# Tail of the expert layer: tile 0 summed from an fp32r hi/lo split, tile 2's residual formed on TensorE

A Trainium2 kernel in raw Bass, reviewed for correctness before it was run.

## The reference

~~~python
import math
import jax, jax.numpy as jnp
from jax import lax
import numpy as np
D_MODEL = 2048
BATCH = 1
SEQ = 128
DEPTH = 1
DEC_BATCH = 1
DEC_SEQ = 512
PAST_LEN = 128
GRID_W = 64
D_RNN = 1024
RNN_BLOCKS = 8
RNN_BS = D_RNN // RNN_BLOCKS
CONV_W = 4
CONV_LEFT = 2
LRU_C = 8.0
N_HEADS = 8
HD = 64
VD = 2 * HD
QK_W = N_HEADS * 2 * HD
ATT_W = N_HEADS * VD
Q_BLOCK = 128
ROPE_BASE = 10000.0
ROPE_AXIS_DIM = HD // 2
N_EXPERTS = 16
D_EXPERT = 1024
EC_FACTOR = 2
EPS = 1e-6
IN_COLS = 2 * D_RNN + 2 * QK_W + ATT_W + 2 * D_MODEL
SPLITS = (D_RNN, 2 * D_RNN, 2 * D_RNN + QK_W, 2 * D_RNN + 2 * QK_W, 2 * D_RNN + 2 * QK_W + ATT_W)
kernel_name = 'hybrid_diffusion_rglru_diffattn_ec'
def rmsnorm(x, g):
    xf = x.astype(jnp.float32)
    r = xf * lax.rsqrt(jnp.mean(xf * xf, axis=-1, keepdims=True) + EPS)
    return (r * g.astype(jnp.float32)).astype(x.dtype)
def modulation(cvec, w_mod, b_mod):
    m = jax.nn.silu(cvec) @ w_mod + b_mod
    return m[..., None, :]
def centred_conv(x, w, b):
    n = x.shape[1]
    xp = jnp.pad(x, ((0, 0), (CONV_LEFT, CONV_W - 1 - CONV_LEFT), (0, 0)))
    out = xp[:, 0:n] * w[0]
    for tap in range(1, CONV_W):
        out = out + xp[:, tap:tap + n] * w[tap]
    return out + b
def block_diag(x, w, b):
    B, n, C = x.shape
    xb = x.reshape(B, n, RNN_BLOCKS, RNN_BS)
    y = jnp.einsum('bnki,kij->bnkj', xb, w.astype(x.dtype))
    return y.reshape(B, n, C) + b.astype(x.dtype)
def _lin_comb(left, right):
    a1, b1 = left
    a2, b2 = right
    return a1 * a2, a2 * b1 + b2
def rglru_bidir(xc, wr, br, wi, bi, lam, h0):
    xf = xc.astype(jnp.float32)
    ys = []
    finals = []
    for d, rev in ((0, False), (1, True)):
        r = jax.nn.sigmoid(block_diag(xf, wr[d], br[d]))
        i = jax.nn.sigmoid(block_diag(xf, wi[d], bi[d]))
        log_a = -LRU_C * r * jax.nn.softplus(-lam[d].astype(jnp.float32))
        a = jnp.exp(log_a)
        bterm = jnp.sqrt(-jnp.expm1(2.0 * log_a)) * (i * xf)
        ca, cb = lax.associative_scan(_lin_comb, (a, bterm), reverse=rev, axis=1)
        h = ca * h0[:, d, None, :].astype(jnp.float32) + cb
        ys.append(h)
        finals.append(h[:, 0] if rev else h[:, -1])
    y = ys[0] + ys[1]
    return y.astype(xc.dtype), jnp.stack(finals, axis=1)
def axial_rope(n):
    rows = n // GRID_W
    row = jnp.repeat(jnp.arange(rows), GRID_W).astype(jnp.float32)
    col = jnp.tile(jnp.arange(GRID_W), rows).astype(jnp.float32)
    inv = ROPE_BASE ** (-jnp.arange(0, ROPE_AXIS_DIM, 2, dtype=jnp.float32) / ROPE_AXIS_DIM)
    ang = jnp.concatenate([row[:, None] * inv, col[:, None] * inv], axis=-1)
    return jnp.cos(ang), jnp.sin(ang)
def apply_rope(x, cos, sin):
    cos = cos[None, :, None, None, :].astype(x.dtype)
    sin = sin[None, :, None, None, :].astype(x.dtype)
    x1 = x[..., :HD // 2]
    x2 = x[..., HD // 2:]
    return jnp.concatenate([x1 * cos - x2 * sin, x2 * cos + x1 * sin], axis=-1)
def diff_attn(q, k, v, lam):
    s = jnp.einsum('bqhcd,bkhcd->bhcqk', q, k).astype(jnp.float32) * (HD ** -0.5)
    p = jax.nn.softmax(s, axis=-1)
    pd = p[:, :, 0] - lam * p[:, :, 1]
    return jnp.einsum('bhqk,bkhd->bqhd', pd.astype(v.dtype), v)
def blocked_diff_attn(q, k, v, lam):
    B, n = q.shape[0], q.shape[1]
    nb = n // Q_BLOCK
    qb = q.reshape(B, nb, Q_BLOCK, N_HEADS, 2, HD).swapaxes(0, 1)
    ob = lax.map(lambda qi: diff_attn(qi, k, v, lam), qb)
    return ob.swapaxes(0, 1).reshape(B, n, N_HEADS, VD)
def token_mixer(h, lp, layer_idx, h0, ctx_k, ctx_v, rope):
    B, n, _ = h.shape
    proj = h @ lp['w_in']
    xr, gr, q, k, v, gates = jnp.split(proj, SPLITS, axis=-1)
    xc = centred_conv(xr, lp['conv_w'], lp['conv_b'])
    y, h_fin = rglru_bidir(xc, lp['lru_wr'], lp['lru_br'], lp['lru_wi'], lp['lru_bi'], lp['lru_lam'], h0)
    out_a = (y * jax.nn.gelu(gr)) @ lp['w_a_out']
    q = q.reshape(B, n, N_HEADS, 2, HD)
    k = k.reshape(B, n, N_HEADS, 2, HD)
    v = v.reshape(B, n, N_HEADS, VD)
    lam_init = 0.8 - 0.6 * math.exp(-0.3 * layer_idx)
    lam = (jnp.exp(jnp.sum(lp['lam_q1'].astype(jnp.float32) * lp['lam_k1'].astype(jnp.float32)))
           - jnp.exp(jnp.sum(lp['lam_q2'].astype(jnp.float32) * lp['lam_k2'].astype(jnp.float32)))
           + lam_init)
    if ctx_k is None:
        o = diff_attn(q, k, v, lam)
    else:
        q = apply_rope(q, *rope)
        k = apply_rope(k, *rope)
        k_all = jnp.concatenate([ctx_k.astype(k.dtype), k], axis=1)
        v_all = jnp.concatenate([ctx_v.astype(v.dtype), v], axis=1)
        o = blocked_diff_attn(q, k_all, v_all, lam)
    o = rmsnorm(o, lp['g_sub']) * (1.0 - lam_init)
    out_b = o.reshape(B, n, ATT_W) @ lp['w_b_out']
    ga, gb = jnp.split(jax.nn.sigmoid(gates), 2, axis=-1)
    out = (ga * out_a + gb * out_b) @ lp['w_o']
    return out, k.reshape(B, n, N_HEADS, 2 * HD), v, h_fin
def expert_choice_ffn(h, w_router, w_gate, w_up, w_down):
    B, n, D = h.shape
    cap = EC_FACTOR * n // N_EXPERTS
    aff = jax.nn.softmax((h @ w_router).astype(jnp.float32), axis=-1)
    vals, idx = lax.top_k(aff.swapaxes(1, 2), cap)
    xs = jax.vmap(lambda hb, ib: hb[ib])(h, idx)
    hid = jax.nn.silu(jnp.einsum('becd,edf->becf', xs, w_gate)) * jnp.einsum('becd,edf->becf', xs, w_up)
    ye = jnp.einsum('becf,efd->becd', hid, w_down) * vals[..., None].astype(h.dtype)
    return jax.vmap(lambda ib, yb: jnp.zeros((n, D), yb.dtype).at[ib.reshape(-1)].add(yb.reshape(-1, D)))(idx, ye)
def trunk_layer(x, mod, lp, layer_idx, h0, ctx_k, ctx_v, rope):
    sh1, sc1, g1, sh2, sc2, g2 = jnp.split(mod, 6, axis=-1)
    h = rmsnorm(x, lp['g_pre1']) * (1 + sc1) + sh1
    t, k, v, h_fin = token_mixer(h, lp, layer_idx, h0, ctx_k, ctx_v, rope)
    x = x + g1 * rmsnorm(t, lp['g_post1'])
    h = rmsnorm(x, lp['g_pre2']) * (1 + sc2) + sh2
    f = expert_choice_ffn(h, lp['w_router'], lp['w_e_gate'], lp['w_e_up'], lp['w_e_down'])
    x = x + g2 * rmsnorm(f, lp['g_post2'])
    return x, k, v, h_fin
def setup_inputs(seed: int = 0) -> dict:
    key = jax.random.key(seed)
    ks = jax.random.split(key, 40)
    f32 = jnp.float32
    def nrm(i, shape, scale):
        return jax.random.normal(ks[i], shape, f32) * scale
    u = jax.random.uniform(ks[39], (DEPTH, 2, D_RNN), f32, 0.9, 0.999)
    return {
        'x_prompt': nrm(0, (BATCH, SEQ, D_MODEL), 1.0),
        'x_sample': nrm(1, (DEC_BATCH, DEC_SEQ, D_MODEL), 1.0),
        'cache_k': nrm(2, (DEC_BATCH, DEPTH, PAST_LEN, N_HEADS, 2 * HD), 1.0),
        'cache_v': nrm(3, (DEC_BATCH, DEPTH, PAST_LEN, N_HEADS, VD), 1.0),
        'state_rnn': nrm(4, (DEC_BATCH, DEPTH, 2, D_RNN), 0.5),
        'c': nrm(5, (DEC_BATCH, D_MODEL), 1.0),
        'c_ctx': nrm(6, (D_MODEL,), 1.0),
        'w_mod': nrm(7, (DEPTH, D_MODEL, 6 * D_MODEL), 0.5 * D_MODEL ** -0.5),
        'b_mod': nrm(8, (DEPTH, 6 * D_MODEL), 0.01),
        'g_pre1': 1.0 + nrm(9, (DEPTH, D_MODEL), 0.05),
        'g_post1': 1.0 + nrm(10, (DEPTH, D_MODEL), 0.05),
        'g_pre2': 1.0 + nrm(11, (DEPTH, D_MODEL), 0.05),
        'g_post2': 1.0 + nrm(12, (DEPTH, D_MODEL), 0.05),
        'w_in': nrm(13, (DEPTH, D_MODEL, IN_COLS), D_MODEL ** -0.5),
        'conv_w': nrm(14, (DEPTH, CONV_W, D_RNN), 0.5),
        'conv_b': nrm(15, (DEPTH, D_RNN), 0.01),
        'lru_wr': nrm(16, (DEPTH, 2, RNN_BLOCKS, RNN_BS, RNN_BS), RNN_BS ** -0.5),
        'lru_br': nrm(17, (DEPTH, 2, D_RNN), 0.01),
        'lru_wi': nrm(18, (DEPTH, 2, RNN_BLOCKS, RNN_BS, RNN_BS), RNN_BS ** -0.5),
        'lru_bi': nrm(19, (DEPTH, 2, D_RNN), 0.01),
        'lru_lam': jnp.log(u) - jnp.log1p(-u),
        'lam_q1': nrm(20, (DEPTH, HD), 0.1),
        'lam_k1': nrm(21, (DEPTH, HD), 0.1),
        'lam_q2': nrm(22, (DEPTH, HD), 0.1),
        'lam_k2': nrm(23, (DEPTH, HD), 0.1),
        'g_sub': 1.0 + nrm(24, (DEPTH, VD), 0.05),
        'w_a_out': nrm(25, (DEPTH, D_RNN, D_MODEL), D_RNN ** -0.5),
        'w_b_out': nrm(26, (DEPTH, ATT_W, D_MODEL), ATT_W ** -0.5),
        'w_o': nrm(27, (DEPTH, D_MODEL, D_MODEL), D_MODEL ** -0.5),
        'w_router': nrm(28, (DEPTH, D_MODEL, N_EXPERTS), D_MODEL ** -0.5),
        'w_e_gate': nrm(29, (DEPTH, N_EXPERTS, D_MODEL, D_EXPERT), D_MODEL ** -0.5),
        'w_e_up': nrm(30, (DEPTH, N_EXPERTS, D_MODEL, D_EXPERT), D_MODEL ** -0.5),
        'w_e_down': nrm(31, (DEPTH, N_EXPERTS, D_EXPERT, D_MODEL), D_EXPERT ** -0.5),
    }
def reference(x_prompt, x_sample, cache_k, cache_v, state_rnn, c, c_ctx, w_mod, b_mod,
              g_pre1, g_post1, g_pre2, g_post2, w_in, conv_w, conv_b, lru_wr, lru_br,
              lru_wi, lru_bi, lru_lam, lam_q1, lam_k1, lam_q2, lam_k2, g_sub, w_a_out,
              w_b_out, w_o, w_router, w_e_gate, w_e_up, w_e_down):
    n_lat = x_sample.shape[1]
    rope = axial_rope(n_lat)
    B_ctx = x_prompt.shape[0]
    B_dec = x_sample.shape[0]
    L_past = cache_k.shape[2]
    xp = x_prompt
    xs = x_sample
    ks_out, vs_out, st_out = [], [], []
    for l in range(DEPTH):
        lp = {
            'g_pre1': g_pre1[l], 'g_post1': g_post1[l], 'g_pre2': g_pre2[l], 'g_post2': g_post2[l],
            'w_in': w_in[l], 'conv_w': conv_w[l], 'conv_b': conv_b[l],
            'lru_wr': lru_wr[l], 'lru_br': lru_br[l], 'lru_wi': lru_wi[l], 'lru_bi': lru_bi[l],
            'lru_lam': lru_lam[l], 'lam_q1': lam_q1[l], 'lam_k1': lam_k1[l],
            'lam_q2': lam_q2[l], 'lam_k2': lam_k2[l], 'g_sub': g_sub[l],
            'w_a_out': w_a_out[l], 'w_b_out': w_b_out[l], 'w_o': w_o[l],
            'w_router': w_router[l], 'w_e_gate': w_e_gate[l], 'w_e_up': w_e_up[l], 'w_e_down': w_e_down[l],
        }
        mod_ctx = modulation(c_ctx[None, :], w_mod[l], b_mod[l])
        h0_ctx = jnp.zeros((B_ctx, 2, D_RNN), jnp.float32)
        xp, k_c, v_c, h_c = trunk_layer(xp, mod_ctx, lp, l, h0_ctx, None, None, None)
        ks_out.append(k_c)
        vs_out.append(v_c)
        st_out.append(h_c.astype(state_rnn.dtype))
        mod_lat = modulation(c, w_mod[l], b_mod[l])
        ctx_k = cache_k[:, l].reshape(B_dec, L_past, N_HEADS, 2, HD)
        ctx_v = cache_v[:, l]
        xs, _, _, _ = trunk_layer(xs, mod_lat, lp, l, state_rnn[:, l], ctx_k, ctx_v, rope)
    new_cache_k = jnp.stack(ks_out, axis=1)
    new_cache_v = jnp.stack(vs_out, axis=1)
    new_state_rnn = jnp.stack(st_out, axis=1)
    return (xp, xs, new_cache_k, new_cache_v, new_state_rnn)
_drawn_inputs = setup_inputs
def setup_inputs(seed=0):
    import zlib
    import numpy as np
    out = dict(_drawn_inputs(seed))
    spreads = {}
    factors = {'g_post2': 4.088,
     'lru_br': 27.709,
     'lru_bi': 6.016,
     'lam_q1': 57.784,
     'lam_k1': 25.704,
     'lam_q2': 5.114,
     'lam_k2': 64.0,
     'g_sub': 3.523}
    for name, (base, spread) in spreads.items():
        noise = np.random.default_rng([zlib.crc32(name.encode()), seed]).standard_normal(out[name].shape)
        drawn = base * np.exp(spread * noise) if base else spread * noise
        out[name] = __import__('jax').numpy.asarray(drawn.astype(out[name].dtype))
    for name, factor in factors.items():
        out[name] = (out[name] * factor).astype(out[name].dtype)
    return out
~~~

## The kernel before

This version passed the check below.

Parts that the change does not touch are left out, as marked.

~~~python
from contextlib import ExitStack
import numpy as np
import concourse.bass as bass
from concourse import mybir
F32 = mybir.dt.float32
F32R = mybir.dt.float32r
U32 = mybir.dt.uint32
ALU = mybir.AluOpType
ACT = mybir.ActivationFunctionType
AX = mybir.AxisListType
P = 128
D = 2048
N_LAT, N_CTX = 512, 128
N_TOK = N_LAT + N_CTX
TT = N_TOK // P
HALF = N_TOK // 2
KT = D // P
D_RNN = 1024
NB = D_RNN // P
NH, HD = 8, 64
PAST = 128
NKEY = PAST + N_LAT
NE = 16
D_EXP = 1024
CAP_LAT, CAP_CTX = 2 * N_LAT // NE, 2 * N_CTX // NE
CAP = CAP_LAT + CAP_CTX
EPS = 1e-6
ATT_SCALE = HD ** -0.5
LAM_INIT = 0.2
GRID_W = 64
V_COL, GATE_COL = 4096, 5120
NRAW = 4
NHL = 2
INC = 32
NEH = 3
NSLOT = 8
UNITS = 24
QUADS = [8, 2, 8, 8, 4, 8, NE * 6]
Q_MOD, Q_V, Q_IN, Q_GATE, Q_AB, Q_O, Q_EXP = (sum(QUADS[:i]) for i in range(7))
CW, CB, BR, BI, LAM_, H0, NEG = 0, 4, 5, 7, 9, 11, 13
NPRM = 15
N_PAR = 13
PER_HEAD = 48
NMOD = 3
MOD_TILES = (3, 3, 3, 3, 2, 2, 0, 0)
MOD_FROM = [sum(MOD_TILES[:n]) for n in range(8)]
START = [("mod", m) for m in range(8)] + [("v", 0)] + [x for h in range(1, 4) for x in [
    ("mod", 8 * h + m) for m in range(4)] + [("v", h)] + [("mod", 8 * h + m) for m in range(4, 8)]]
MOD_AT = {m: i for i, (what, m) in enumerate(START) if what == "mod"}
V_AT = {m: i for i, (what, m) in enumerate(START) if what == "v"}
assert all(i % NRAW == m for m, i in V_AT.items()) and len(START) == (Q_V + 1) * NRAW
ORDER = (4, 2, 3, 0, 1)
XS_GROUPS = (slice(0, 6), slice(6, 12), slice(12, 16))
# ... lines 54 to 75 left out
def trunk(nc, a, out_ctx, out_lat, out_k, out_v, out_state):
    ctx = ExitStack()
    with ctx:
# ... lines 79 to 88 left out
        def sem(name):
            return ctx.enter_context(nc.semaphore(name))
        def dram(name, shape):
            return nc.dram_tensor(name, shape, F32).ap()
        UB = D * 4
# ... lines 94 to 111 left out
        PLACED = {}
# ... lines 113 to 123 left out
        A = place(s0, [("m_rows", [P, 2, 512], F32), ("spare", [P, 3 * 1024], F32), ("junk0", [P, D], F32),
# ... lines 125 to 145 left out
        C = place(s0, [("rope", [P, 2, N_LAT], F32), ("k_turn", [P, N_LAT], F32), ("q_turn", [P, N_LAT], F32),
# ... lines 147 to 182 left out
        L = place(reg1, [(n, [P, N_TOK], F32) for n in
# ... lines 184 to 186 left out
        G = place(s0 + KT * N_TOK * 4, [("gate", [P, 2, 2, N_TOK], F32), ("mix_b", [P, N_TOK], F32)])
# ... lines 188 to 190 left out
        VL = at("vec_rows2", [P, 2, D], F32, late)
        NA, NB_ = 3 * P, 2 * P
# ... lines 193 to 211 left out
        T = place(s0 + TT * D * 4, [("aff", [P, 16], F32), ("affT", [NE, N_TOK], F32), ("vals", [NE, CAP], F32),
# ... lines 213 to 228 left out
        E = place(eb, [("xs", [P, D], F32), ("ye", [P, D], F32), ("hid", [P, D_EXP], F32)])
# ... lines 230 to 232 left out
        hid_lo = at("hid_lo", [P, 8, P], F32R, late + UB + 192)
        raw2_at = rb + 2 * UB
        assert eb + 20480 + 2 * KT * P * 4 + 8 * P * 4 <= raw2_at and (late + UB + 192 - eb) % (P * 4) == 0
        raw2 = at("raw2", [P, 3, D], F32, raw2_at)
        assert raw2_at + 3 * UB <= rb + KT * N_TOK * 4
        raw3 = at("raw3", [P, D], F32, late)
        junk2 = at("junk2", [P, D], F32, rb)
        gained = at("gained", [P, TT, D], F32, split_at)
        y_split = at("y_split", [P, D], F32R, eb)
        ramp = at("ramp", [P, N_LAT], F32, PLACED["wr"])
        assert PLACED["swr"] == PLACED["wr"] + 1024 and PLACED["sm"] >= PLACED["wr"] + 2048
        sel_tok = at("sel_tok", [P, N_LAT], F32R, late + UB + 192 + 8 * P * 4)
        G2 = at("G2", [P, 2, D], F32, raw_at)
        assert PLACED["idx_e"] + 64 <= late, PLACED["idx_e"] - s0 - TT * UB
        state_rows = at("state_rows", [2 * NB, P], F32, PLACED["affT"])
        ps = ctx.enter_context(nc.psum_tensor("ps", [P, 8, 512], F32))
        d_mod = dram("d_mod", [2, 6 * D])
        d_proj = dram("d_proj", [72 * P, N_TOK])
        d_v = dram("d_v", [N_TOK, D_RNN])
        d_z = dram("d_z", [KT * P, N_TOK])
        d_vec = dram("d_vec", [6, D])
        d_h2 = dram("d_h2", [N_TOK, D])
        d_f = dram("d_f", [N_TOK, D])
        raw_loaded = [sem(f"raw_loaded{i}") for i in range(2 * NRAW)]
        mod_loaded = [sem(f"mod_loaded{i}") for i in range(NMOD)]
# ... lines 258 to 263 left out
        S = {n: sem(n) for n in (
# ... lines 265 to 285 left out
            "hidT_hi", "hidT_lo", "val_set", "ye_ready", "scattered", "g2_loaded",
            "y_out", "passed", "v_free", "turns0_loaded",
            "stage_free", "g_stage_free", "k_new_free", "o_n_free", "ye_free")}
        LATER = {"state_turned": ("rows_turned", 2), "state_row": ("cols_ready", 1), "state_stored": ("c_loaded", 48),
                 "rrows_turned": ("rows3_turned", 8), "bias_in": ("lam_val", 1), "bias_out": ("lam_spread", 1),
                 "swr_ready": ("a1_ready", 4), "o_squared": ("o_sq", NH), "rcols_ready": ("prm_set", NH),
                 "rs1_sum": ("small_dve", 2 + 2 * NH), "rs1_sqrt": ("small_act", 2), "f_sqrt": ("sqrt_x", TT),
                 "y_done": ("x2_ready", TT + 2), "pdT_hi": ("tok_hi", KT), "v_hi": ("mod_summed", 4), "v_lo": ("tok_lo", KT),
                 "qk_hi": ("xt_act", 2 * TT), "qk_lo": ("xt_dve", 2 * TT),
                 "part_taken": ("xt_act", 2 * TT + 2 * NH), "logit_summed": ("xt_dve", 2 * TT + 2 * NH),
                 "y_hi": ("silu_done", NE), "y_lo": ("hidT_lo", 2 * NE), "f_summed": ("hidT_done", 2 * NE),
                 "f_gained": ("val_set", NE), "f_half": ("up_half", NE),
                 "gates_hi": ("row_act", 8), "gates_lo": ("small_dve", 2)}
        for name, (early, _) in LATER.items():
            S[name] = S[early]
        CREDIT = {"mod_used": KT, "m_row_ready": 1, "bank_taken": TT, "v_free": 1, "in_taken": 2, "stage_free": 2,
                  "gate_taken": 2, "g_stage_free": 2, "k_new_free": 1, "o_ready": 1, "o_n_free": 1, "pdT_taken": 1,
                  "mix_done": 2, "ye_ready": 4, "ye_free": 1}
        def give(eng, *names):
            for n in names:
                eng.sem_inc(S[n], CREDIT[n])
        def wait(eng, name, value):
            eng.wait_ge(S[name], value + (LATER[name][1] if name in LATER else CREDIT.get(name, 0)))
        def used(n):
            return 2 * n + 2 * NHL
        def half_of(p):
            return slice(p * 1024, (p + 1) * 1024)
        def gate_slot(j):
            return j % 2
        def split_hi(act, quad, j, fine=False, slot=None):
# ... lines 316 to 319 left out
            for p in range(2 if fine else 1):
                act.wait_ge(halves_used, 2 * u + (p + 1 if fine else 2))
                s = half_of(p) if fine else slice(0, D)
                act.activation(w_hi[:, j % NHL, s], raw[:, slot, s], ACT.Copy).then_inc(hi_ready, 1 if fine else 2)
        def split_lo(dve, quad, j, fine=False, slot=None):
            quad, j = quad + j // NRAW, j % NRAW
            slot = j if slot is None else slot
            u = quad * NRAW + j
            for p in range(2 if fine else 1):
                dve.wait_ge(hi_ready, 2 * u + (p + 1 if fine else 2))
                s = half_of(p) if fine else slice(0, D)
                dve.tensor_tensor(w_lo[:, j % NHL, s], raw[:, slot, s], w_hi[:, j % NHL, s].bitcast(F32),
                                  ALU.subtract).then_inc(lo_ready, 1 if fine else 2)
        F_UNIT = KT + 2
        LAST = NE - 1
        TAIL = (0, 1, 2, TT - 1, 3)
        def f_slot(t):
            return raw_slot(F_UNIT + t)
        def f_loaded(t):
            j = (F_UNIT + t) % NSLOT
            return raw_loaded[j], (Q_EXP * INC if j < NRAW else 0) + (UNITS // NSLOT * NE + 1) * 16
        def unit_left(eng, k):
            eng.wait_ge(lo_ready, 2 * NRAW + 2 * (exp_unit(LAST, k) + 1))
        def raw_slot(k):
# ... lines 344 to 351 left out
        def exp_split_hi(act, e, k):
            first = isinstance(e, int) and e == 0 and k < NEH
            act.wait_ge(raw_loaded[k % NSLOT], exp_loads(e, k))
            act.wait_ge(halves_used, used(Q_EXP * NRAW) if first else 2 * exp_unit(e, k))
            act.activation(we_hi[:, k % NEH, :], raw_slot(k), ACT.Copy).then_inc(hi_ready, 2)
        def exp_split_lo(dve, e, k):
            dve.wait_ge(hi_ready, 2 * exp_unit(e, k) + 2)
# ... lines 359 to 365 left out
        def v_split_hi(act, kq, fine):
            start_loaded(act, V_AT[kq])
            for p in range(2 if fine else 1):
                act.wait_ge(halves_used, 2 * (Q_V * NRAW + kq) + 2)
                s = half_of(p) if fine else slice(0, D)
                act.activation(w_hi[:, kq % NHL, s], raw[:, kq, s], ACT.Copy).then_inc(hi_ready, 1 if fine else 2)
        def z_tile(k):
            if k < 6:
                return (z_a[:, 0, :], z_a[:, 1, :], z_a[:, 2, :], z_b[:, 0, :], z_b[:, 1, :], C["k"][:])[k]
            return zT[:, k, :] if k < KT - 1 else C["o_n"][:]
        def ab_banks(n, br):
            if n < 2:
                return ((slice(4, 6), slice(0, 2)), (slice(6, 8), slice(2, 4)))[n][br]
            return ((slice(4, 6), slice(6, 8)), (slice(0, 2), slice(2, 4)))[n % 2][br]
        def change(eng, k, drained=True):
            if drained:
                eng.drain().then_inc(phase, 1)
# ... lines 383 to 395 left out
        def halves(tile):
            return tile.rearrange("p (a n) -> p a n", a=2)
        def blocks(x):
            return x.rearrange("p (b n) -> p b n", b=4)
        def even_odd(x):
# ... lines 401 to 415 left out
        def _(sp):
            def load(quad, j, parts, lag=NRAW):
                sp.wait_ge(lo_ready, 2 * (quad * NRAW + j + 1) + 2 * (NRAW - lag))
                for dst, src in parts:
                    sp.dma_start(dst, src).then_inc(raw_loaded[j], INC // 2)
            w_mod, w_in = a["w_mod"][0], a["w_in"][0]
            def wide(w, j, kq, c0):
# ... lines 423 to 430 left out
            def start_load(i, parts):
# ... lines 432 to 437 left out
                for dst, src in parts:
                    sp.dma_start(dst, src).then_inc(raw_loaded[i % NRAW], INC // 2)
            for i, (what, n) in enumerate(START):
                if what == "mod":
# ... lines 442 to 546 left out
                expert(e)
            for v in range(2):
                unit_left(sp, KT + v)
                sp.dma_start(G2[:, v, :], row(d_vec[4 + v:5 + v, :])).then_inc(S["g2_loaded"], 16)
            sp.wait_ge(S["scattered"], LAST * 16)
            for t in range(TT - 1):
                unit_left(sp, F_UNIT + t)
                sp.dma_start(f_slot(t), d_f[t * P:(t + 1) * P, :]).then_inc(f_loaded(t)[0], 16)
            wait(sp, "state_row", 1)
            sp.dma_start(out_state[0, 0].rearrange("d (b p) -> (d b) p", p=P), state_rows[:]
                         ).then_inc(S["state_stored"], 16)
            unit_left(sp, F_UNIT + TT - 1)
            sp.wait_ge(S["scattered"], NE * 16)
            sp.dma_start(f_slot(TT - 1), d_f[N_LAT:N_TOK, :]).then_inc(f_loaded(TT - 1)[0], 16)
            for i, t in enumerate(TAIL):
                for p in range(2 if i == TT - 1 else 1):
                    wait(sp, "y_done", i + p + 1)
                    s = half_of(p) if i == TT - 1 else slice(0, D)
                    dst = out_lat[0, t * P:(t + 1) * P, s] if t < TT - 1 else out_ctx[0][:, s]
                    sp.dma_start(dst, gained[:, t, s]).then_inc(S["y_out"], 16)
            sp.wait_ge(S["y_out"], (TT + 1) * 16)
            wait(sp, "state_stored", 16)
        @block.gpsimd
        def _(pool):
            give(pool, "v_free", "stage_free", "g_stage_free", "k_new_free", "o_n_free", "ye_free")
            def plain():
                pool.sem_inc(S["passed"], 1)
            def stored(done, value, free):
                pool.wait_ge(S[done], value)
                pool.sem_inc(S[free], 1)
            def flat(x):
                return x.rearrange("(r p) -> r p", p=P)
# ... lines 579 to 591 left out
            for dst, src in loads:
                pool.dma_start(dst, src).then_inc(par_loaded, 16)
            pool.memset(A["zero"][:], 0.0).then_inc(pool_own, 1)
            pool.wait_ge(pool_own, 1)
# ... lines 596 to 772 left out
        def _(act):
# ... lines 774 to 776 left out
            for dst, src in ((r1[0:16, :], a["c"][0]), (r1[16:32, :], a["c_ctx"])):
                act.dma_start(dst, src.rearrange("(r p) -> r p", p=P)).then_inc(S["c_loaded"], 16)
            act.dma_start(ident[:], a["ident"]).then_inc(S["c_loaded"], 16)
            act.wait_ge(S["const_set"], 1)
            act.activation(misc[:, 4:5], eps_col, ACT.Silu)
# ... lines 782 to 872 left out
            def head(h, final):
# ... lines 874 to 893 left out
                def lru_root(d):
                    act.wait_ge(S["lru_q"], h * 2 + d + 1)
                    act.activation(L[f"lr{d}"][:], L[f"ld{d}"][:], ACT.Sqrt).then_inc(S["lru_sqrt"], 1)
                def exps(qt):
                    act.wait_ge(S["score_max"], h * TT + qt + 1)
# ... lines 899 to 910 left out
                def take_T(qt):
# ... lines 912 to 919 left out
                    else:
                        act.activation(pc_hi[:], ps[:, 4, 0:P], ACT.Copy).then_inc(S["pdT_hi"], 1)
                split_hi(act, Q_GATE + h, 1)
                act.wait_ge(S["prm_set"], h + 1)
# ... lines 924 to 927 left out
                wait(act, "o_n_free", h)
                act.activation(q_hi[:], C["q"][:], ACT.Copy).then_inc(S["qk_hi"], 1)
                act.wait_ge(S["kt_taken"], h * 2 + 2)
                act.activation(k_hi[:], C["k_all"][:], ACT.Copy).then_inc(S["qk_hi"], 1)
                take(0, 1)
                lru_decay(0)
# ... lines 934 to 953 left out
                act.wait_ge(S["v_loaded"], h * 32 + 32)
                act.activation(v_hi[:], C["v"][:], ACT.Copy).then_inc(S["v_hi"], 1)
                split_hi(act, Q_GATE + h, 4)
                take_T(4)
# ... lines 958 to 997 left out
            def mixed_hi(x, kq, cols):
                for k in range(4 * kq, 4 * kq + 4):
                    if x is hiA and (k == 0 or k >= KT - 2):
                        wait(act, "mix_done", max(k + 1, KT - 2))
                    act.activation(x[:, k, :], mix[:, k, cols], ACT.Copy).then_inc(S["split_in_hi"], 1)
            act.wait_ge(halves_used, used((Q_AB + 4) * 4))
            def squares(ps_, c):
                b, n = o_banks(ps_, c)
                for i in range(n):
# ... lines 1007 to 1012 left out
                    act.activation((junk_a, junk_b)[ps_][:], ps[:, b + i, :], ACT.Square,
                                   accum_out=stats[:, 16 + 4 * t + c:17 + 4 * t + c]).then_inc(S["o_squared"], 1)
            def first_root(ps_):
                wait(act, "rs1_sum", ps_ + 1)
# ... lines 1017 to 1052 left out
            for c in range(4):
# ... lines 1054 to 1070 left out
                if c < 3:
                    act.wait_ge(S["logit_done"], c + 1)
                    act.activation(part_rows[:], ps[:, 6, 0:P], ACT.Copy).then_inc(S["part_taken"], 1)
                if 0 < c < 3:
                    exp_logits(c)
# ... lines 1076 to 1083 left out
            act.wait_ge(S["logit_done"], 4)
            act.activation(logit_rows[:], ps[:, 6, 0:2 * P], ACT.Copy).then_inc(S["x2T_taken"], 1)
            act.activation(misc[:, 5:6], eps_col, ACT.Exp)
            act.wait_ge(S["logit_max"], 4)
            for i in range(2):
                act.activation(aff2[:, i, :], lg2[:, i, :], ACT.Exp, bias=T["sm"][:, 2 + i:3 + i],
                               accum_out=T["sm"][:, 4 + i:5 + i]).then_inc(S["logit_exp"], 1)
            act.activation(misc[:, 4:5], eps_col, ACT.Silu)
            for k in range(NEH):
                exp_split_hi(act, 0, k)
            def take_xs(e, par):
                for g, ks in enumerate(XS_GROUPS):
                    act.wait_ge(S["xsT_done"], 3 * e + g + 1)
                    act.activation(xs_hi[:, ks, P - CAP:], by_block(ps[:, 4 * par + 1 + g, 0:(ks.stop - ks.start) * CAP]), ACT.Copy).then_inc(S["xs_hi_done"], 1)
            def last_rows(e, a_):
                act.wait_ge(S["val_set"], e + 1)
                for p in range(2):
                    act.wait_ge(halves_used, used(exp_unit(e, UNITS)) - 1 + p)
                    for c in (2 * p, 2 * p + 1):
                        act.activation(y_split[0:CAP_LAT, c * 512:(c + 1) * 512], ps[0:CAP_LAT, a_ + c, :], ACT.Identity,
                                       scale=T["val_e"][0:CAP_LAT, :]).then_inc(S["y_hi"], 1)
                    act.activation(E["ye"][0:CAP_CTX, half_of(p)].rearrange("p (b n) -> p b n", b=2),
                                   ps[CAP_LAT:CAP, a_ + 2 * p:a_ + 2 * p + 2, :], ACT.Identity,
                                   scale=T["val_e"][CAP_LAT:CAP, :]).then_inc(S["ye_ready"], 1)
            def expert(e, par, last):
                a_, b_ = 4 * par, 4 - 4 * par
                for k in range(NEH, UNITS + (0 if last else NEH)):
                    if k < UNITS:
# ... lines 1112 to 1114 left out
                    if k == 10:
                        act.wait_ge(halves_used, used(exp_unit(e, 8)))
                        act.activation(E["hid"][0:CAP, :].rearrange("p (b n) -> p b n", b=2), ps[0:CAP, a_:a_ + 2, :],
                                       ACT.Silu).then_inc(S["silu_done"], 1)
                    if k == 17:
                        for h in range(2):
                            act.wait_ge(S["hidT_done"], 2 * e + h + 1)
                            act.activation(hid_hi[:, 4 * h:4 * h + 4, P - CAP:], by_block(ps[:, (a_, b_)[h], 0:4 * CAP]), ACT.Copy).then_inc(S["hidT_hi"], 1)
                    if k == 19 and not last:
                        take_xs(e + 1, 1 - par)
                if last:
                    last_rows(e, a_)
                    return
                act.wait_ge(halves_used, used(exp_unit(e, UNITS)))
                act.wait_ge(S["val_set"], e + 1)
                act.activation(E["ye"][0:CAP, 0:1024].rearrange("p (b n) -> p b n", b=2), ps[0:CAP, a_:a_ + 2, :],
                               ACT.Identity, scale=T["val_e"][0:CAP, :]).then_inc(S["ye_ready"], 1)
            take_xs(0, 0)
            with act.Fori(0, NE // 2 - 1) as i:
                expert(2 * i, 0, False)
                expert(2 * i + 1, 1, False)
            expert(NE - 2, 0, False)
            expert(NE - 1, 1, True)
            act.activation(misc[:, 4:5], eps_col, ACT.Sqrt)
            for i, t in enumerate(TAIL):
                if t < TT - 1:
                    wait(act, "f_summed", t + 1)
                    f = ps[:, 4 * (t % 2):4 * (t % 2) + 4, :]
                else:
                    act.wait_ge(*f_loaded(t))
                    f = blocks(f_slot(t))
                if i:
                    own.settle()
                    own.done(act.activation(blocks(junk2[:]), f, ACT.Square, accum_out=stats[:, t:t + 1]))
                    own.settle()
                else:
                    for p in range(2):
                        act.activation(junk2[:, half_of(p)].rearrange("p (b n) -> p b n", b=2), f[:, 2 * p:2 * p + 2, :],
                                       ACT.Square, accum_out=stats[:, 5 * p:5 * p + 1]).then_inc(S["f_half"], 1)
                    wait(act, "f_half", 3)
                act.activation(stats[:, 8 + t:9 + t], stats[:, t:t + 1], ACT.Sqrt, bias=eps_col, scale=1.0 / D
                               ).then_inc(S["f_sqrt"], 1)
        @block.vector
        def _(dve):
            give(dve, "m_row_ready", "pdT_taken", "bank_taken", "o_ready", "mix_done", "ye_ready")
            dve.sem_inc(lo_ready, 2 * NRAW + 2 * Q_V * NRAW)
            own = Own(dve, dve_own)
            TS, TTn, STT = dve.tensor_scalar, dve.tensor_tensor, dve.scalar_tensor_tensor
            dve.memset(eps_col, EPS)
            dve.memset(mean_mat[:], 1.0 / P)
            dve.memset(A["ones_row"][:], 1.0).then_inc(S["const_set"], 1)
            own.done(dve.memset(A["ones2"][:], 0.0))
            own.settle()
            own.done(dve.memset(A["ones2"][:, 0:4:3], 1.0))
            own.settle()
# ... lines 1170 to 1177 left out
            def norm_diagonal(t):
                dve.wait_ge(S["sqrt_x"], t + 1)
                own.done(dve.reciprocal(stats[:, 16 + t:17 + t], stats[:, 8 + t:9 + t]))
                own.settle()
                TS(A["diag"][:, t % 2, :], ident[:], stats[:, 16 + t:17 + t], None, ALU.mult).then_inc(S["xn_ready"], 1)
            def take_x(t):
                for kq in (1, 3):
# ... lines 1185 to 1201 left out
            def tokens(k):
                dve.wait_ge(S["tok_hi"], k + 1)
                TTn(lo[:, k, :], xT[:, k, :], hi[:, k, :].bitcast(F32), ALU.subtract).then_inc(S["tok_lo"], 1)
            dve.wait_ge(S["rows_turned"], 2)
            own.done(dve.tensor_copy(A["cols_b"][:], ps[:, 4, 0:48]))
# ... lines 1207 to 1241 left out
            own.settle()
            TS(A["lams"][0:1, 5:6], A["lams"][0:1, 4:5], LAM_INIT, None, ALU.add).then_inc(S["lam_val"], 1)
            lam16, sa, sb_, sc_, sd = A["cols2"][:, 72:88], A["sp_a"][:], A["sp_b"][:], A["sp_c"][:], A["sp_d"][:]
            own.done(TS(sc_, lam16, -1.0, None, ALU.mult))
# ... lines 1246 to 1333 left out
            def gates_lo(n):
                wait(dve, "gates_hi", 2 * n + 1)
                TTn(xc_lo[:], xc[:], xc_hi[:].bitcast(F32), ALU.subtract).then_inc(S["gates_lo"], 1)
                wait(dve, "gates_hi", 2 * n + 2)
                TTn(lw_lo[:], C["lru_w"][:], lw_hi[:].bitcast(F32), ALU.subtract).then_inc(S["gates_lo"], 1)
            for u in range(32):
                g, n = u // 8, u % 8
# ... lines 1341 to 1360 left out
            def branch(k):
                dve.wait_ge(S["split_in_hi"], k + 1)
                TTn(lo[:, k, :], z_tile(k), hi[:, k, :].bitcast(F32), ALU.subtract).then_inc(S["split_in_lo"], 1)
            def ab_second_lo(p):
                dve.wait_ge(hi_ready, 2 * (Q_AB * NRAW + 1) + p + 1)
                TTn(w_lo[:, 1, half_of(p)], raw[:, 1, half_of(p)], w_hi[:, 1, half_of(p)].bitcast(F32), ALU.subtract
                    ).then_inc(lo_ready, 1)
            def head(h, final):
                split_lo(dve, Q_GATE + h, 1)
                dve.wait_ge(S["rope_loaded"], 16)
                def rotate(i, x, turned, loaded, dst):
                    dve.wait_ge(S[loaded], h * 80 + 16)
                    dve.wait_ge(S["turns0_loaded"], 8 * 16)
# ... lines 1374 to 1594 left out
            def logits(q):
# ... lines 1596 to 1604 left out
                own.settle()
                TS(sm[:, 1:2], sm[:, 0:1], -1.0, None, ALU.mult).then_inc(S["logit_max"], 1)
            def affinities(q):
                dve.wait_ge(S["logit_exp"], q + 1)
                own.done(dve.reciprocal(sm[:, 3:4], sm[:, 2:3]))
                own.settle()
                TS(aff[:], aff[:], sm[:, 3:4], None, ALU.mult).then_inc(S["aff_ready"], 1)
            def take_first():
                dve.wait_ge(S["x2T_done"], 17)
                dve.tensor_copy(x2T_pair[:, 0:4, P:2 * P], ps[:, 2, :].rearrange("p (k n) -> p k n", k=4)
                                ).then_inc(S["x2T_dve"], 1)
            def last_affinities():
# ... lines 1617 to 1622 left out
                own.settle()
                TS(sm[:, 2:4], sm[:, 0:2], -1.0, None, ALU.mult).then_inc(S["logit_max"], 1)
                own.done(dve.tensor_copy(idxf_a[:], idx_a[:]))
                own.settle()
# ... lines 1627 to 1746 left out
                    TTn(xs_lo[:, ks, P - CAP:], by_block(ps[:, 4 * par + 1 + g, 0:(ks.stop - ks.start) * CAP]),
                        xs_hi[:, ks, P - CAP:].bitcast(F32), ALU.subtract
                        ).then_inc(S["xs_lo_done"], 1)
            def select_rows(step):
                one, mine = T["sm"][:, 6:7], T["sm"][:, 7:8]
                if step == 0:
                    own.done(dve.memset(one, 1.0))
                elif step == 1:
                    own.settle()
                    ones = one.to_broadcast([P, N_LAT])
                    own.done(dve.tensor_tensor_scan(ramp[:], ones, ones, -1.0, ALU.mult, ALU.add))
                elif step == 2:
                    for r in range(2):
                        own.done(dve.tensor_copy(mine[CAP_LAT * r:CAP_LAT * (r + 1), :], T["idx_t"][0:CAP_LAT, LAST:NE]))
                else:
                    own.settle()
                    TS(sel_tok[:], ramp[:], mine, None, ALU.is_equal)
            def expert(e, par, last):
                a_, b_ = 4 * par, 4 - 4 * par
                for k in range(NEH, UNITS + (0 if last else NEH)):
                    if k == NEH and not last:
                        dve.wait_ge(S["xsT_done"], 3 * e + 3)
                    if k == 12:
                        wait(dve, "ye_free", e)
                    if k == 17:
                        dve.wait_ge(S["silu_done"], e + 1)
                        for h in range(2):
                            if h == 0:
# ... lines 1775 to 1777 left out
                            hid = E["hid"][0:CAP, h * 512:(h + 1) * 512]
                            TTn(hid, hid, ps[0:CAP, a_ + 2 + h, :], ALU.mult).then_inc(S["hid_done"], 1)
                        for h in range(2):
                            dve.wait_ge(S["hidT_hi"], 2 * e + h + 1)
                            TTn(hid_lo[:, 4 * h:4 * h + 4, P - CAP:], by_block(ps[:, (a_, b_)[h], 0:4 * CAP]),
                                hid_hi[:, 4 * h:4 * h + 4, P - CAP:].bitcast(F32), ALU.subtract
# ... lines 1784 to 1794 left out
                        wait(dve, "state_turned", 1)
                        dve.tensor_copy(state_rows[:], ps[0:16, b_ + 3, 0:P]).then_inc(S["state_row"], 1)
                    if k == 12 and last:
                        dve.tensor_copy(T["sidx"][0:CAP_CTX, :], T["idx_t"][CAP_LAT:CAP, e:e + 1])
                    elif k == 12:
                        dve.tensor_copy(T["sidx"][0:CAP, :], T["idx_t"][0:CAP, bass.ds(e, 1)])
                    if k == 12:
                        dve.tensor_copy(T["val_e"][0:CAP, :], T["val_t"][0:CAP, bass.ds(e, 1)]
                                        ).then_inc(S["val_set"], 1)
                    if k == 19 and not last:
                        take_xs(e + 1, 1 - par)
                if last:
                    for c in range(4):
                        wait(dve, "y_hi", c + 1)
                        cs = slice(c * 512, (c + 1) * 512)
                        STT(y_split[CAP_LAT:2 * CAP_LAT, cs], ps[0:CAP_LAT, a_ + c, :], T["val_e"][0:CAP_LAT, :],
                            y_split[0:CAP_LAT, cs].bitcast(F32), ALU.mult, ALU.subtract).then_inc(S["y_lo"], 1)
                    return
                dve.wait_ge(S["val_set"], e + 1)
                dve.wait_ge(halves_used, used(exp_unit(e, UNITS)))
                TS(E["ye"][0:CAP, 1024:].rearrange("p (b n) -> p b n", b=2), ps[0:CAP, a_ + 2:a_ + 4, :],
                   T["val_e"][0:CAP, :], None, ALU.mult).then_inc(S["ye_ready"], 1)
            for k in range(NEH):
                exp_split_lo(dve, 0, k)
            take_xs(0, 0)
# ... lines 1820 to 1825 left out
            def gain(i, t):
                if i == 0:
                    for p in range(2):
                        wait(dve, "f_half", p + 1)
                        if p:
                            TTn(stats[:, 0:1], stats[:, 0:1], stats[:, 5:6], ALU.add).then_inc(S["f_half"], 1)
                        last = TTn(gained[:, t, half_of(p)].rearrange("p (b n) -> p b n", b=2), ps[:, 2 * p:2 * p + 2, :],
                                   G2[:, 0, half_of(p)].rearrange("p (b n) -> p b n", b=2), ALU.mult)
                elif t < TT - 1:
                    wait(dve, "f_sqrt", i + 1)
                    last = TTn(blocks(gained[:, t, :]), ps[:, 4 * (t % 2):4 * (t % 2) + 4, :], blocks(G2[:, 0, :]), ALU.mult)
                else:
                    dve.wait_ge(*f_loaded(t))
                    last = TTn(gained[:, t, :], f_slot(t), G2[:, 1, :], ALU.mult)
                last.then_inc(S["f_gained"], 1)
                wait(dve, "f_gained", i + 1)
            def result(i, t):
                wait(dve, "f_sqrt", i + 1)
                own.done(dve.reciprocal(stats[:, 16 + t:17 + t], stats[:, 8 + t:9 + t]))
                own.settle()
                for p in range(2 if i == TT - 1 else 1):
                    s = half_of(p) if i == TT - 1 else slice(0, D)
                    STT(gained[:, t, s], gained[:, t, s], stats[:, 16 + t:17 + t], t_out[:, t, s], ALU.mult, ALU.add
                        ).then_inc(S["y_done"], 1)
            for i, t in enumerate(TAIL):
                gain(i, t)
                result(i, t)
        @block.tensor
        def _(pe):
            pe.sem_inc(halves_used, 2 * NHL + 2 * Q_V * NRAW)
            def turn(out, in_, n=P):
                return pe.transpose(out, in_, ident[0:n, 0:n])
            pe.wait_ge(S["c_loaded"], 48)
# ... lines 1859 to 2007 left out
            def mean_square(h):
                pe.wait_ge(S["o_sq"], h + 1)
                pe.matmul(ps[:, 2, :], mean_mat[:], o_sq[:, 0:N_LAT], start=True, stop=True)
                pe.matmul(ps[:, 3, 0:P], mean_mat[:], o_sq[:, N_LAT:], start=True, stop=True).then_inc(S["ms_done"], 1)
            def head(h, steps):
                def keys():
# ... lines 2014 to 2215 left out
            for c in range(4):
                for kq in range(4):
# ... lines 2218 to 2222 left out
                    if c == 2 and kq == 1:
                        wait(pe, "bias_in", 1)
                        pe.matmul(ps[:, 0, 64:64 + 2 * NE], mean_mat[:], bias_sum[:].rearrange("p v e -> p (v e)"),
                                  start=True, stop=True).then_inc(S["bias_out"], 1)
            def amid_second(c, kq):
                turns_at, routes_at = (2, 3) if c == 0 else (1, 2)
# ... lines 2229 to 2247 left out
            turn(ps[0:CAP, 7, 0:NE], T["idx_f"][:], NE).then_inc(S["topT_done"], 1)
            def turn_xs(b, blocks, done):
                for k in blocks:
                    n = k % 6 if k < 12 else k - 12
# ... lines 2252 to 2263 left out
            def expert(e, par, last_one):
# ... lines 2265 to 2277 left out
                for h in range(2):
                    pe.wait_ge(S["hid_done"], 2 * e + h + 1)
                    for k in range(4):
                        last = turn(ps[:, (a_, b_)[h], k * CAP:(k + 1) * CAP],
                                    E["hid"][0:CAP, (4 * h + k) * P:(4 * h + k + 1) * P], CAP)
                    last.then_inc(S["hidT_done"], 1)
                    if h == 0 and last_one:
                        wait(pe, "ye_ready", 2 * e)
# ... lines 2286 to 2295 left out
                    for p in range(2):
                        expert_half(e, KT + k, p, out, a_ + 2 * p, hid_hi[:, k, P - CAP:], hid_lo[:, k, P - CAP:], k == 0, k == 7)
            pe.wait_ge(S["gathered"], 16)
            for ks in XS_GROUPS:
                turn_xs(0, range(ks.start, ks.stop), True)
            with pe.Fori(0, NE // 2 - 1) as i:
                expert(2 * i, 0, False)
                expert(2 * i + 1, 1, False)
            expert(NE - 2, 0, False)
            expert(NE - 1, 1, True)
            for t in range(TT - 1):
                b = 4 * (t % 2)
                pe.wait_ge(*f_loaded(t))
                if t == 0:
                    wait(pe, "state_row", 1)
                if t == 1:
                    wait(pe, "y_lo", 4)
                    wait(pe, "ye_ready", 2 * NE)
                if t >= 2:
                    wait(pe, "f_gained", t - 1)
                for c in range(4):
                    pe.matmul(ps[:, b + c, :], ident[:], f_slot(t)[:, c * 512:(c + 1) * 512], start=True, stop=False)
                for c in range(4):
                    if t == 0:
                        wait(pe, "y_lo", c + 1)
                    last = pe.matmul(ps[:, b + c, :], sel_tok[:, t * P:(t + 1) * P], y_split[:, c * 512:(c + 1) * 512],
                                     start=False, stop=True)
                last.then_inc(S["f_summed"], 1)
_INS = ["x_prompt", "x_sample", "cache_k", "cache_v", "state_rnn", "c", "c_ctx", "w_mod", "b_mod", "g_pre1", "g_post1",
        "g_pre2", "g_post2", "w_in", "conv_w", "conv_b", "lru_wr", "lru_br", "lru_wi", "lru_bi", "lru_lam", "lam_q1",
        "lam_k1", "lam_q2", "lam_k2", "g_sub", "w_a_out", "w_b_out", "w_o", "w_router", "w_e_gate", "w_e_up",
        "w_e_down"]
_OUTS = [(1, N_CTX, D), (1, N_LAT, D), (1, 1, N_CTX, NH, 2 * HD), (1, 1, N_CTX, NH, 2 * HD), (1, 1, 2, D_RNN)]
def kernel(**inputs):
    import concourse.bacc as bacc
    from concourse.bass_utils import run_bass_kernel_spmd
    nc = bacc.Bacc("TRN2", target_bir_lowering=False, num_devices=1)
    given = {n: np.ascontiguousarray(inputs[n]) for n in _INS}
    given["rope"] = rope_tables()
    given["ident"] = np.eye(P, dtype=np.float32)
    arrays, aps = {}, {}
    for n, x in given.items():
        arrays[f"in_{n}"] = x
        aps[n] = nc.dram_tensor(f"in_{n}", x.shape, mybir.dt.from_np(x.dtype), kind="ExternalInput").ap()
    outs = [nc.dram_tensor(f"out_{i}", s, F32, kind="ExternalOutput").ap() for i, s in enumerate(_OUTS)]
# ... lines 2341 to 2344 left out
~~~

## The change

The change shortens the end of the kernel. The first output tile's partial sum `d_f` is split into `f_hi` and `f_lo` while the last expert finishes, so its identity matmuls run in fp32r instead of fp32. Tile 2's final residual moves from VectorE to TensorE: the identity times `t_out` plus a diagonal `spread` times `gained` accumulates in PSUM, and ScalarE copies it out. Retired raw slots hold the split pair, and the new signals reuse semaphores that have finished their earlier duty.

~~~diff
--- before.py
+++ after.py
@@ -241,8 +241,12 @@
         y_split = at("y_split", [P, D], F32R, eb)
         ramp = at("ramp", [P, N_LAT], F32, PLACED["wr"])
         assert PLACED["swr"] == PLACED["wr"] + 1024 and PLACED["sm"] >= PLACED["wr"] + 2048
         sel_tok = at("sel_tok", [P, N_LAT], F32R, late + UB + 192 + 8 * P * 4)
+        ident_r = at("ident_r", [P, P], F32R, late + UB + 192 + 8 * P * 4 + N_LAT * 4)
+        spread = at("spread", [P, P], F32, late + UB + 192 + 9 * P * 4 + N_LAT * 4)
+        f_hi = at("f_hi", [P, D], F32R, late)
+        f_lo = at("f_lo", [P, D], F32R, raw2_at)
         G2 = at("G2", [P, 2, D], F32, raw_at)
         assert PLACED["idx_e"] + 64 <= late, PLACED["idx_e"] - s0 - TT * UB
         state_rows = at("state_rows", [2 * NB, P], F32, PLACED["affT"])
         ps = ctx.enter_context(nc.psum_tensor("ps", [P, 8, 512], F32))
@@ -294,8 +298,10 @@
                  "qk_hi": ("xt_act", 2 * TT), "qk_lo": ("xt_dve", 2 * TT),
                  "part_taken": ("xt_act", 2 * TT + 2 * NH), "logit_summed": ("xt_dve", 2 * TT + 2 * NH),
                  "y_hi": ("silu_done", NE), "y_lo": ("hidT_lo", 2 * NE), "f_summed": ("hidT_done", 2 * NE),
                  "f_gained": ("val_set", NE), "f_half": ("up_half", NE),
+                 "f0_hi": ("hidT_hi", 2 * NE), "f0_lo": ("hid_done", 2 * NE), "y2_done": ("silu_done", NE + 4),
+                 "spread_set": ("hid_done", 2 * NE + 1), "y2_summed": ("hidT_done", 2 * NE + TT - 1),
                  "gates_hi": ("row_act", 8), "gates_lo": ("small_dve", 2)}
         for name, (early, _) in LATER.items():
             S[name] = S[early]
         CREDIT = {"mod_used": KT, "m_row_ready": 1, "bank_taken": TT, "v_free": 1, "in_taken": 2, "stage_free": 2,
@@ -555,16 +561,20 @@
             wait(sp, "state_row", 1)
             sp.dma_start(out_state[0, 0].rearrange("d (b p) -> (d b) p", p=P), state_rows[:]
                          ).then_inc(S["state_stored"], 16)
             unit_left(sp, F_UNIT + TT - 1)
+            wait(sp, "f_summed", 1)
             sp.wait_ge(S["scattered"], NE * 16)
             sp.dma_start(f_slot(TT - 1), d_f[N_LAT:N_TOK, :]).then_inc(f_loaded(TT - 1)[0], 16)
-            for i, t in enumerate(TAIL):
-                for p in range(2 if i == TT - 1 else 1):
-                    wait(sp, "y_done", i + p + 1)
-                    s = half_of(p) if i == TT - 1 else slice(0, D)
-                    dst = out_lat[0, t * P:(t + 1) * P, s] if t < TT - 1 else out_ctx[0][:, s]
-                    sp.dma_start(dst, gained[:, t, s]).then_inc(S["y_out"], 16)
+            for i, t in enumerate((0, 1, TT - 1)):
+                wait(sp, "y_done", i + 1)
+                dst = out_lat[0, t * P:(t + 1) * P, :] if t < TT - 1 else out_ctx[0]
+                sp.dma_start(dst, gained[:, t, :]).then_inc(S["y_out"], 16)
+            wait(sp, "y2_done", 1)
+            sp.dma_start(out_lat[0, 2 * P:3 * P, :], f_slot(2)).then_inc(S["y_out"], 16)
+            for p in range(2):
+                wait(sp, "y_done", 4 + p)
+                sp.dma_start(out_lat[0, 3 * P:, half_of(p)], gained[:, 3, half_of(p)]).then_inc(S["y_out"], 16)
             sp.wait_ge(S["y_out"], (TT + 1) * 16)
             wait(sp, "state_stored", 16)
         @block.gpsimd
         def _(pool):
@@ -1095,8 +1105,12 @@
                 for g, ks in enumerate(XS_GROUPS):
                     act.wait_ge(S["xsT_done"], 3 * e + g + 1)
                     act.activation(xs_hi[:, ks, P - CAP:], by_block(ps[:, 4 * par + 1 + g, 0:(ks.stop - ks.start) * CAP]), ACT.Copy).then_inc(S["xs_hi_done"], 1)
             def last_rows(e, a_):
+                act.activation(misc[:, 4:5], eps_col, ACT.Sqrt)
+                unit_left(act, UNITS - 2)
+                act.wait_ge(*f_loaded(0))
+                act.activation(f_hi[:], f_slot(0), ACT.Copy).then_inc(S["f0_hi"], 1)
                 act.wait_ge(S["val_set"], e + 1)
                 for p in range(2):
                     act.wait_ge(halves_used, used(exp_unit(e, UNITS)) - 1 + p)
                     for c in (2 * p, 2 * p + 1):
@@ -1134,9 +1148,8 @@
                 expert(2 * i, 0, False)
                 expert(2 * i + 1, 1, False)
             expert(NE - 2, 0, False)
             expert(NE - 1, 1, True)
-            act.activation(misc[:, 4:5], eps_col, ACT.Sqrt)
             for i, t in enumerate(TAIL):
                 if t < TT - 1:
                     wait(act, "f_summed", t + 1)
                     f = ps[:, 4 * (t % 2):4 * (t % 2) + 4, :]
@@ -1153,8 +1166,10 @@
                                        ACT.Square, accum_out=stats[:, 5 * p:5 * p + 1]).then_inc(S["f_half"], 1)
                     wait(act, "f_half", 3)
                 act.activation(stats[:, 8 + t:9 + t], stats[:, t:t + 1], ACT.Sqrt, bias=eps_col, scale=1.0 / D
                                ).then_inc(S["f_sqrt"], 1)
+            wait(act, "y2_summed", 1)
+            act.activation(blocks(f_slot(2)), ps[:, 0:4, :], ACT.Copy).then_inc(S["y2_done"], 1)
         @block.vector
         def _(dve):
             give(dve, "m_row_ready", "pdT_taken", "bank_taken", "o_ready", "mix_done", "ye_ready")
             dve.sem_inc(lo_ready, 2 * NRAW + 2 * Q_V * NRAW)
@@ -1755,8 +1770,9 @@
                     own.settle()
                     ones = one.to_broadcast([P, N_LAT])
                     own.done(dve.tensor_tensor_scan(ramp[:], ones, ones, -1.0, ALU.mult, ALU.add))
                 elif step == 2:
+                    own.done(dve.tensor_copy(ident_r[:], ident[:]))
                     for r in range(2):
                         own.done(dve.tensor_copy(mine[CAP_LAT * r:CAP_LAT * (r + 1), :], T["idx_t"][0:CAP_LAT, LAST:NE]))
                 else:
                     own.settle()
@@ -1803,8 +1819,10 @@
                                         ).then_inc(S["val_set"], 1)
                     if k == 19 and not last:
                         take_xs(e + 1, 1 - par)
                 if last:
+                    wait(dve, "f0_hi", 1)
+                    TTn(f_lo[:], f_slot(0), f_hi[:].bitcast(F32), ALU.subtract).then_inc(S["f0_lo"], 1)
                     for c in range(4):
                         wait(dve, "y_hi", c + 1)
                         cs = slice(c * 512, (c + 1) * 512)
                         STT(y_split[CAP_LAT:2 * CAP_LAT, cs], ps[0:CAP_LAT, a_ + c, :], T["val_e"][0:CAP_LAT, :],
@@ -1842,8 +1860,11 @@
             def result(i, t):
                 wait(dve, "f_sqrt", i + 1)
                 own.done(dve.reciprocal(stats[:, 16 + t:17 + t], stats[:, 8 + t:9 + t]))
                 own.settle()
+                if t == 2:
+                    TS(spread[:], ident[:], stats[:, 16 + t:17 + t], None, ALU.mult).then_inc(S["spread_set"], 1)
+                    return
                 for p in range(2 if i == TT - 1 else 1):
                     s = half_of(p) if i == TT - 1 else slice(0, D)
                     STT(gained[:, t, s], gained[:, t, s], stats[:, 16 + t:17 + t], t_out[:, t, s], ALU.mult, ALU.add
                         ).then_inc(S["y_done"], 1)
@@ -2304,24 +2325,38 @@
             expert(NE - 2, 0, False)
             expert(NE - 1, 1, True)
             for t in range(TT - 1):
                 b = 4 * (t % 2)
-                pe.wait_ge(*f_loaded(t))
-                if t == 0:
+                if t:
+                    pe.wait_ge(*f_loaded(t))
+                else:
+                    wait(pe, "f0_lo", 1)
                     wait(pe, "state_row", 1)
                 if t == 1:
                     wait(pe, "y_lo", 4)
                     wait(pe, "ye_ready", 2 * NE)
                 if t >= 2:
                     wait(pe, "f_gained", t - 1)
                 for c in range(4):
-                    pe.matmul(ps[:, b + c, :], ident[:], f_slot(t)[:, c * 512:(c + 1) * 512], start=True, stop=False)
+                    cs = slice(c * 512, (c + 1) * 512)
+                    if t:
+                        pe.matmul(ps[:, b + c, :], ident[:], f_slot(t)[:, cs], start=True, stop=False)
+                    else:
+                        pe.matmul(ps[:, b + c, :], ident_r[:], f_hi[:, cs], start=True, stop=False)
+                        pe.matmul(ps[:, b + c, :], ident_r[:], f_lo[:, cs], start=False, stop=False)
                 for c in range(4):
                     if t == 0:
                         wait(pe, "y_lo", c + 1)
                     last = pe.matmul(ps[:, b + c, :], sel_tok[:, t * P:(t + 1) * P], y_split[:, c * 512:(c + 1) * 512],
                                      start=False, stop=True)
                 last.then_inc(S["f_summed"], 1)
+            wait(pe, "f_gained", 3)
+            for c in range(4):
+                pe.matmul(ps[:, c, :], ident[:], t_out[:, 2, c * 512:(c + 1) * 512], start=True, stop=False)
+            wait(pe, "spread_set", 1)
+            for c in range(4):
+                last = pe.matmul(ps[:, c, :], spread[:], gained[:, 2, c * 512:(c + 1) * 512], start=False, stop=True)
+            last.then_inc(S["y2_summed"], 1)
 _INS = ["x_prompt", "x_sample", "cache_k", "cache_v", "state_rnn", "c", "c_ctx", "w_mod", "b_mod", "g_pre1", "g_post1",
         "g_pre2", "g_post2", "w_in", "conv_w", "conv_b", "lru_wr", "lru_br", "lru_wi", "lru_bi", "lru_lam", "lam_q1",
         "lam_k1", "lam_q2", "lam_k2", "g_sub", "w_a_out", "w_b_out", "w_o", "w_router", "w_e_gate", "w_e_up",
         "w_e_down"]
~~~

## The check

The check is the build for the chip, then a run in the instruction-level simulator with its race detector on. The run must end, and the outputs must be finite and agree with the reference within bounds. The ways it can end:

A. it passes
B. a data race: two accesses to the same memory (SBUF, PSUM or DRAM) that nothing orders, a PSUM bank conflict among them
C. a semaphore race: a wait that different increments can meet, or an increment or clear that is not ordered with a wait and can change what the wait sees
D. deadlock or hang: instructions wait on each other for ever, whether the build finds the cycle, the simulator stops, or the run times out
E. NaN or inf turns up in an output or on the way
F. wrong values: finite, but they differ from the reference by more than the check allows
G. a read of memory that was never written or still holds another tile's data, or an access out of bounds
H. the build refuses the kernel: no space, an operand or instruction that the hardware rules do not allow, or a check of the builder such as low-precision accumulation
I. the chip stops the program with an error

## The review, before the run

**Slot reuse, the place that deserves least trust.** The f tiles occupy units 18 to 22, so `f_slot(0..4)` are slots 2 to 6 of eight. Slot 7 holds only unit 23. `f_hi` lies at `late` (the bytes of `raw3`) and `f_lo` at `raw2_at` (`raw2[0]`). The body of `raw_slot` is not shown.
- ACT waits `unit_left(act, UNITS - 2)`, which is unit 22, before it writes `f_hi`.
- SP gained `wait(sp, "f_summed", 1)` before it loads `f_slot(TT - 1)`, also unit 22.
- Both waits fit exactly if slot 6 is `late` and slot 7 is `raw2[0]`. `f_lo` then follows VectorE's own last read of unit 23, after ACT's hi copy of that unit.
- If the order were instead raw2[0], raw2[1], raw2[2], raw3, `f_lo` would overwrite `f_slot(2)`, and `f_hi` would race with VectorE's read of unit 23. The added SP wait would then serve no purpose, so that order is unlikely.

**Other space.** `ident_r` starts 14528 bytes past `late`, right after `sel_tok`. `spread` covers 15040 to 15552, inside the 16384 bytes of the dead `vec_rows2`. `gained` is not written until tile 0 is summed.

**Semaphore counts.**
- `hidT_hi` gets 2·NE from experts; `f0_hi` is the next increment, also from ACT.
- `hid_done` gets 2·NE, then `f0_lo`, then `spread_set`, all from VectorE.
- `silu_done` gets NE, then four `y_hi`, so `y2_done` waits for NE+5.
- `hidT_done` gets 2·NE, then four `f_summed`, so `y2_summed` waits for 2·NE+5.
- `y_done` now counts t=0, 1, 4, then two halves of 3. SP waits for 1, 2, 3, 4, 5.
- `y_out` receives 3+1+2 = 6 stores, equal to `TT + 1`.

**Tile 0 ordering.** SP loads it after `scattered` reaches `LAST * 16`, which needs nothing from the last expert's rows. ACT waits `f_loaded(0)`, VectorE waits `f0_hi`, and TensorE waits `f0_lo`, so dropping TensorE's direct load wait is safe. `ident_r` is written earlier in VectorE's order than `f0_lo`. `state_row` still protects bank 3.

**Deadlock.** SP has issued loads 0 to 3 before it waits for `f_summed`. ACT's new wait needs only load 0. Expert 14's scatter depends on rows both engines produced before the last expert. There is no cycle.

**Tile 2 and PSUM.** TensorE reuses banks 0–3 after `wait(pe, "f_gained", 3)`. That gain waited for `f_sqrt` 3, which follows ACT's settled square, so both readers are done. ACT and VectorE then read banks 4–7 for tile 3 while TensorE writes 0–3, so no bank is shared. The Trainium skill page "PSUM — Partial Sum Buffer" makes any two engines on one bank and quadrant a collision; the waits prevent it. The first matmul per bank has `start=True`, and later ones accumulate.

**Output of tile 2.** `gained[:, 2, :]` is not touched after its gain, because `result` returns early. ACT writes `f_slot(2)` after `y2_summed`, so TensorE's read of that slot is over. SP stores it after `y2_done`.

**Same-engine hazards.** `own.settle()` stands between the reciprocal and `spread`. `f_lo` over unit 23 is a write after a read on VectorE with no wait on that read. The queue's order should cover it.

**Numerics and operands.** `ident_r` holds exact ones and zeros. `f_hi + f_lo` uses the kernel's existing fp32r split, and both matmul operands are F32R. Tile 2 uses fp32 operands; `spread` is diagonal, so its transpose is itself. All new tiles are fully written before they are read. The earlier Sqrt table warm-up is followed only by Copy, Identity, Square and Sqrt.

Chances: A 70%, B 16%, C 1%, D 4%, E 1%, F 4%, G 2%, H 2%, I 0%.

Forecast: A

## The result

The version failed with a data race.

~~~text
RaceCondition: Single-core race (core 0)
WRITE(f_lo_210) without proper synchronization with prior op READ(raw2_200) which is DVE instruction #1865, but this WRITE is only synchronized with DVE instructions through #1864.
Prior Instruction I-6342 : DVE TensorTensor out=[dt.float32r@we_lo_192_set+4096:[[6144, 128], [1, 2048]]] in=[dt.float32@raw2_200_set:[[6144, 128], [1, 2048]], dt.float32@we_hi_191_set+4096:[[6144, 128], [1, 2048]]] op=AluOpType.subtract  update:S[lo_ready]+=2
Current Instruction I-6344 : DVE TensorTensor wait:S[hidT_hi]>=33 out=[dt.float32r@f_lo_210_set:[[2048, 128], [1, 2048]]] in=[dt.float32@raw_49_set+4096:[[8192, 128], [1, 2048]], dt.float32@f_hi_209_set:[[2048, 128], [1, 2048]]] op=AluOpType.subtract  update:S[hid_done]++1
~~~

## The repair

A later version passed the same check. Against the failing version:

~~~diff
--- before.py
+++ after.py
@@ -1815,18 +1815,19 @@
                     elif k == 12:
                         dve.tensor_copy(T["sidx"][0:CAP, :], T["idx_t"][0:CAP, bass.ds(e, 1)])
                     if k == 12:
                         dve.tensor_copy(T["val_e"][0:CAP, :], T["val_t"][0:CAP, bass.ds(e, 1)]
                                         ).then_inc(S["val_set"], 1)
                     if k == 19 and not last:
                         take_xs(e + 1, 1 - par)
                 if last:
                     wait(dve, "f0_hi", 1)
+                    unit_left(dve, UNITS - 1)
                     TTn(f_lo[:], f_slot(0), f_hi[:].bitcast(F32), ALU.subtract).then_inc(S["f0_lo"], 1)
                     for c in range(4):
                         wait(dve, "y_hi", c + 1)
                         cs = slice(c * 512, (c + 1) * 512)
                         STT(y_split[CAP_LAT:2 * CAP_LAT, cs], ps[0:CAP_LAT, a_ + c, :], T["val_e"][0:CAP_LAT, :],
                             y_split[0:CAP_LAT, cs].bitcast(F32), ALU.mult, ALU.subtract).then_inc(S["y_lo"], 1)
                     return
                 dve.wait_ge(S["val_set"], e + 1)
                 dve.wait_ge(halves_used, used(exp_unit(e, UNITS)))
~~~

## Why

**The fault.** `f_lo = at("f_lo", [P, D], F32R, raw2_at)` gives `f_lo` the bytes of `raw2[:, 0, :]`, a raw slot that the last expert still uses. In `expert(..., last)` the code then runs:

- `wait(dve, "f0_hi", 1)`
- `TTn(f_lo[:], f_slot(0), f_hi[:].bitcast(F32), ALU.subtract)`

No wait orders this write behind VectorE's own last read of the slot.

**The two instructions.** The prior one is a subtract that reads `raw2` from its start and `we_hi` at +4096, writes `we_lo` at +4096, and adds 2 to `lo_ready`. That is `exp_split_lo`. An offset of 4096 elements is buffer 2 of three, so the unit has k % NEH = 2, and 23 % 3 = 2. The current instruction waits `S[hidT_hi]>=33`. `f0_hi` is `("hidT_hi", 2 * NE)`, so its first increment is 2·16 + 1 = 33. Its input `raw_49_set+4096` is slot 2 of `raw`, which is `f_slot(0)`: unit 18, and 18 % 8 = 2.

**What the wait covers.** ACT gives `f0_hi` after `unit_left(act, UNITS - 2)`, that is, once VectorE has finished splitting unit 22. Through `f0_hi`, VectorE's own work up to unit 22's subtract is therefore known to be complete. The threshold for unit 23 is 2 higher, and those 2 are exactly the increment of the prior instruction. Any earlier reader of `raw2` would have been covered, so the uncovered one is unit 23's.

This fits the message: the write is synchronized with VectorE through #1864, and the read is #1865. The detector did not accept the engine's program order for this pair.

**The repair.** `unit_left(dve, UNITS - 1)` waits for `lo_ready` at `2 * NRAW + 2 * (exp_unit(LAST, 23) + 1)`. Only the completion of unit 23's subtract brings `lo_ready` to that value. It adds a true order: the read is over before the write starts. It cannot hang for want of a giver, because VectorE issued that subtract before the wait. It is the only line of the repair, and it is a real ordering rather than a renaming or a relocation that merely quiets the check.

**What the repair leaves alone.** The move of tile 2 to TensorE, `spread`, `ident_r`, the shared semaphores, SP's added `wait(sp, "f_summed", 1)`, and the placement of `f_hi` and `f_lo` all stay as they were in the version that passed.

**What is not settled.** The body of `raw_slot` is left out, so the link from slot 7 to `raw2[0]` is inferred from the offsets and from the ordering argument above. That #1864 is unit 22's subtract is also inferred. Whether the chip would ever give a wrong value from this pair was not run, and neither was the cost of the added wait.

## On a chip

Nothing shown settles whether a chip would go wrong here. The Trainium skill page "VectorE: DVE Perf Modes" measures stale data when one VectorE instruction reads what the previous one wrote without a semaphore. It measures no write after a read, and although its drain picture has the earlier instruction's last input consumed before the next one starts, the page adds that a next instruction which is not held starts earlier, without saying by how much.

## The review in hindsight

The review found the exact pair and then dismissed it: "`f_lo` over unit 23 is a write after a read on VectorE with no wait on that read. The queue's order should cover it." It assumed that program order on one engine counts as ordering for the race detector, and cited no line for that.

The code gave grounds for doubt. In the ScalarE tail, `own.settle()` stands before `junk2` is overwritten, although no instruction shown there reads `junk2`. VectorE likewise waits on its own increment in `wait(dve, "f_gained", i + 1)`. This kernel thus buys same-engine order with semaphores, though these two cases are a write after a write and a read after a write, not a write after a read.

The numbers were already in the review too. It placed `f_lo` on unit 23's slot and noted that `f0_hi` rests on `unit_left(act, UNITS - 2)`, unit 22. Setting the two side by side shows a gap of one unit, an increment of 2 on `lo_ready`, which no wait closed.

Its other doubt, the order of the slots, was resolved the right way. B stood at 16%, with the true mechanism in the text.

## What to carry to other kernels

When a new buffer is laid over a retired slot, list the last reader and the last writer of that slot on every engine and DMA queue, the writing engine included, and find what orders the new write behind each, such as a wait that its completion must satisfy or an explicit drain. Program order on one engine did not count as ordering for this pair in this race detector. A wait that reaches the writer through another engine covers, of the writer's own earlier work, no more than that engine had waited for, so compare its threshold with the unit that last used the slot.
